# Transformer trunk: gated delta mixing, spatial gating, differential attention, MLP, output

A Trainium2 kernel in Tile, and a series of changes to it. Each change is traced through the code, then its result is given.

`even_mix` runs two streams of work together. The chain (`ahead`, `solve`, `inverse`, `prep`, `step`) carries a delta-rule recurrence over eight systems of 128 tokens, while `fill` supplies projections, gating and output mixing in small units that `pump` counts out between the slots of the chain. TensorE multiplies split fp32 operands into PSUM tags of two slots each, VectorE and ScalarE empty the tiles, these two and GpSimd transform them in SBUF, and DMA keeps intermediates such as `uv_dram` and `z_dram` in DRAM. Large SBUF tiles share single-slot tags such as `A0` to `A5`, so each new tile waits for the last access to the one before it. `Ordered` adds issue-order edges from fill matmuls to chain matmuls three slots back, and the set `made` and the list `closed` guard program order while the kernel is built.

## The inputs

The reference program's inputs, by name, type and shape:

~~~text
x: float32 [1, 1024, 1024]
p: float32 [2, 1, 1024, 256]
ln_mix_e: float32 [1, 1024]
w_in_e: float32 [1, 1024, 3080]
gmlp_v_gain: float32 [1, 512]
gmlp_ws: float32 [1, 4, 128, 128]
gmlp_bs: float32 [1, 4, 128]
gdn_conv: float32 [1, 4, 1536]
gdn_a_log: float32 [1, 4]
gdn_dt_bias: float32 [1, 4]
gdn_out_gain: float32 [1, 128]
w_out_e: float32 [1, 1024, 1024]
ln_mix_o: float32 [1, 1024]
w_qkv_o: float32 [1, 1024, 3072]
attn_q_gain: float32 [1, 64]
attn_k_gain: float32 [1, 64]
diff_lambda: float32 [1, 4, 64]
attn_sub_gain: float32 [1, 128]
w_out_o: float32 [1, 1024, 1024]
ln_mlp: float32 [2, 1024]
w_mlp1: float32 [2, 1024, 4096]
w_mlp2: float32 [2, 4096, 1024]
ln_ple: float32 [2, 1024]
w_ple_gate: float32 [2, 1024, 1024]
w_ple_proj: float32 [2, 256, 1024]
~~~

## The kernel

This version passes the check below. Parts that the changes do not touch are left out, as marked.

~~~python
import functools
import itertools
import math
from contextlib import ExitStack
import concourse.bass as bass
import concourse.tile as tile
from concourse import mybir
from concourse.masks import make_identity
F32 = mybir.dt.float32
F32R = mybir.dt.float32r
AF = mybir.ActivationFunctionType
ALU = mybir.AluOpType
AX = mybir.AxisListType
PSUM = bass.MemoryType.PSUM
DRAM = bass.MemoryType.DRAM
P = 128
D = 1024
S = 1024
KT = D // P
NT = S // P
HT = 512
EPS = 1e-6
TB = 4
RB = 8
AHEAD = 7
WB = 12
EARLY = 3000
LAG = 3
KA = (6, 5)
MARKS = ((64, 50), (192, 144), (223, 168))
TAIL = 220
FILLA, FILLB, FILLC = 40, 64, 48
FILLS = (24, 24, 24, 24, 28, 28, 28, 28)
def f32(ap):
    return ap.bitcast(F32)
class Ordered:
    def __init__(self, tc):
        self.tc, self.engine = tc, tc.nc.tensor
        self.fill = False
        self.start(0)
    def start(self, lag):
        self.lag, self.last, self.before = lag, None, [None] * lag
        self.floor = None
    def slot(self):
        self.before.append(self.last)
    def behind(self, inst, mark):
        self.tc.add_manual_dep(inst.ins, mark, mybir.DependencyInfo(mybir.DependencyClass.NoSync, mybir.DependencyReason.DATA), reason="order of issue")
    def _next(self, inst):
        self.mark = inst.ins.name
        if self.floor:
            self.behind(inst, self.floor)
        if not self.lag:
            return
        if not self.fill:
            self.last = inst.ins
        elif self.before[-self.lag] is not None:
            self.behind(inst, self.before[-self.lag].name)
    def matmul(self, *a, **k):
        self._next(self.engine.matmul(*a, **k))
    def transpose(self, *a, **k):
        self._next(self.engine.transpose(*a, **k))
class Weight:
# ... lines 63 to 78 left out
    def at(self, k, cols=slice(None)):
        return [x[:, k % self.per, cols] for x in self.tiles[k // self.per]]
class Proj:
    def __init__(self, label, srcs, m, units, n, lo_engine=None):
        self.label, self.srcs, self.m, self.units, self.n, self.lo_engine = label, srcs, m, units, n, lo_engine
class Trunk:
    def __init__(self, tc, ctx):
        self.tc, self.nc = tc, tc.nc
        nc = self.nc
        self.cp = ctx.enter_context(tc.tile_pool(name="const", bufs=1))
        self.wp = ctx.enter_context(tc.tile_pool(name="w", bufs=2))
        self.hp = ctx.enter_context(tc.tile_pool(name="hs", bufs=1))
        self.tp = ctx.enter_context(tc.tile_pool(name="tmp", bufs=TB))
        self.sp = ctx.enter_context(tc.tile_pool(name="small", bufs=2))
        self.rp = ctx.enter_context(tc.tile_pool(name="region", bufs=1))
        self.ps = ctx.enter_context(tc.tile_pool(name="ps", bufs=2, space=PSUM))
        self.wide = ("mm",)
        self.dp = ctx.enter_context(tc.tile_pool(name="dram", bufs=1, space=DRAM))
        self.n = self.turn = 0
        self.pe = Ordered(tc)
        self.ident = self.cp.tile([P, P], F32, name="ident")
        make_identity(nc, self.ident)
        self.identr = self.cp.tile([P, P], F32R, name="identr")
        nc.vector.tensor_copy(self.identr, self.ident)
        self.ones = self.cp.tile([P, 1], F32, name="ones")
        nc.vector.memset(self.ones, 1.0)
        self.mhalf = self.cp.tile([P, 8], F32, name="mhalf")
        nc.vector.memset(self.mhalf, -0.5)
        warm = self.cp.tile([P, 1], F32, name="warm")
        nc.scalar.activation(warm, self.ones, AF.Tanh)
        self.hs = [None, None]
    def nm(self, s):
        self.n += 1
        return f"{s}_{self.n}"
    def tmp(self, cols=HT):
        t = self.tp.tile([P, HT], F32, tag="t", name=self.nm("t"))
        return t if cols == HT else t[:, :cols]
    def slot(self, tag, shape, dt=F32, name="s"):
        return self.rp.tile(shape, dt, tag=tag, name=self.nm(name))
    def aux(self, shape, tag, name):
        return self.ps.tile(shape, F32, tag=tag, name=self.nm(name))
    def mm_ps(self):
        self.turn += 1
        return self.aux([P, HT], self.wide[self.turn % len(self.wide)], "mm")
    def aux_ps(self):
        return self.aux([P, HT], "aux", "aux")
    def raw(self, n, m):
        return self.wp.tile([P, n, m], F32, tag="raw", name=self.nm("raw"), bufs=RB)
    def parts(self, raw, lo_engine):
        hi, lo = (self.wp.tile(list(raw.shape), F32R, tag="w", name=self.nm("w"), bufs=WB) for _ in range(2))
        return self.split(raw, hi, lo, lo_engine)
    def weight(self, ap, nk, m, lo_engine=None, per=2):
        w = Weight(self, [(ap, 0)], nk, m, lo_engine, per)
        w.split()
        return w
    def stream(self, projs, first=None):
        def load(j):
            if j < len(projs):
                return Weight(self, projs[j].srcs, KT, projs[j].m, projs[j].lo_engine)
        nxt, later = first or load(0), []
        nxt.split()
        for j, cur in enumerate(projs):
            w, nxt = nxt, load(j + 1)
            for u, after in enumerate(cur.units(w)):
                for f in later:
                    f()
                later = [after] if after else []
                if nxt:
                    nxt.split(min(4, u * 4 // cur.n + 1))
                elif u >= cur.n - 1:
                    while later:
                        later.pop()()
                yield
    def mm3(self, ps, a, b, first, last, more=False):
        mm = functools.partial(self.pe.matmul, skip_group_check=more)
        mm(ps, lhsT=a[0], rhs=b[0], start=first, stop=False)
        mm(ps, lhsT=a[0], rhs=b[1], start=False, stop=False)
        mm(ps, lhsT=a[1], rhs=b[0], start=False, stop=last)
    def new_hs(self):
        self.hs_new = [[None] * KT, [None] * KT]
        self.sqs = [None, None]
        self.r, self.rb = [None, None], [None, None]
    def hs_parts(self, half, k):
        return [self.hp.tile([P, HT], F32R, tag=f"{u}{half}{k}", name=self.nm(u)) for u in ("hi", "lo")]
    def split(self, src, hi, lo, lo_engine=None):
        self.nc.scalar.copy(hi, src)
        (lo_engine or self.nc.vector).tensor_tensor(lo, src, f32(hi), ALU.subtract)
        return hi, lo
# ... lines 167 to 172 left out
    def add_square(self, half, h):
        nc = self.nc
        if self.sqs[half] is None:
            self.sqs[half] = self.sp.tile([P, HT], F32, tag=f"sqs{half}", name=self.nm("sqs"), bufs=1)
# ... lines 177 to 181 left out
    def take_hs(self, half, ms=None, rows=True):
        self.r[half], self.rb[half] = self.rms(half, self.sqs[half], ms, rows)
        self.hs[half] = self.hs_new[half]
    def rms(self, half, sqs, ms=None, rows=True):
        nc = self.nc
        if ms is None:
# ... lines 188 to 190 left out
            ms = self.sp.tile([P, 4], F32, tag="ms", name=self.nm("ms"))
            nc.vector.tensor_scalar(ms, pt[:, 0:4], 1.0 / D, EPS, ALU.mult, ALU.add)
        r = self.sp.tile([P, 4], F32, tag=f"r{half}", name=self.nm("r"))
        nc.gpsimd.tensor_tensor(r, ms, self.mhalf[:, 0:4], ALU.pow)
        rb = None
        if rows:
# ... lines 197 to 199 left out
            rb = self.sp.tile([P, HT], F32, tag=f"rb{half}", name=self.nm("rb"), bufs=1)
            nc.scalar.copy(rb, pb)
        return r, rb
    def mlp(self, x, x_tags, gain, w1, w2, gain_next, h_dram, p):
        nc = self.nc
        NCH = 8
        x11, x21, x12, x22 = x[0][0:4], x[0][4:], x[1][0:4], x[1][4:]
        b11, b21 = self.hs_new[0][0:4], self.hs_new[0][4:]
        def tt(out, a, b, op):
            nc.vector.tensor_tensor(out, a, b, op)
            return out
        def large(tags):
            hi, lo = (self.slot(t, [P, 4, HT], F32R, "t") for t in tags)
            return [(hi[:, k], lo[:, k]) for k in range(4)]
# ... lines 214 to 231 left out
            def make_t1():
                b22.extend(self.split(x22[k], *self.hs_parts(1, 4 + k)) for k in range(4))
                return [self.split(t1s[k], *t) for k, t in enumerate(large((x_tags[0][1], x_tags[1][1])))]
            return t3, t2, make_t4, make_t1
        gd = [[self.dp.tile([2, P, HT], F32, name=self.nm("gd")) for _ in range(NCH)] for _ in range(7)]
        us, g11s, marks = {}, {}, []
        def load(out, src):
            self.pe.behind(nc.sync.dma_start(out, src), marks[-AHEAD])
# ... lines 240 to 255 left out
        def tiles(tags, name):
            return [self.slot(t, [P, HT], F32, name) for t in tags]
        def relu2(g, src):
            nc.scalar.activation(g, src, AF.Relu)
            nc.scalar.activation(g, g, AF.Square)
        def save(n, c, g):
            for i in range(2):
                nc.sync.dma_start(gd[n - 1][c][i], g[i])
        def places(c):
            o = 2 * (c % 2)
            us[c], g11s[c] = tiles((f"c{o}", f"c{o + 1}"), "u"), tiles((f"c{4 + o}", f"c{5 + o}"), "g")
            return us[c], g11s[c]
# ... lines 268 to 277 left out
        def rest(c):
            u, g11 = us.pop(c), g11s.pop(c)
            g12, g21, g22 = (tiles((f"c{8 + 2 * i}", f"c{9 + 2 * i}"), "g") for i in range(3))
            v, g2 = ([self.sp.tile([P, HT], F32, tag=f"{n}{h}", name=self.nm("v"), bufs=1) for n in ("sqs", "rb")] for h in range(2))
# ... lines 282 to 327 left out
        away = {c: self.dp.tile([4, P, HT], F32, name=self.nm("away")) for c in (2, 3)}
# ... lines 329 to 347 left out
        def fetch(h, m):
            for k in range(m, m + 4):
                load(acc[k][h], h_dram[k, :, h * HT : (h + 1) * HT])
        self.new_hs()
        raws, ring = itertools.cycle((0, 1, 4, 5)), itertools.cycle((2, 6, 8, 10))
        NK = 16
        keep = {}
        def kept(half, k):
            return self.hp.tile([P, 1, HT], F32, tag=f"{('hi', 'lo')[k % 2]}{half}{k // 2}", name=self.nm("keep"))
# ... lines 357 to 360 left out
        def left(n, kt):
            def raw():
                return self.raw(1, HT)
# ... lines 364 to 380 left out
            return load2(raw(), int(n == 4), 1, kt)
        def product2(n, ps=None, beside={}):
            new = not ps
            ps = ps or [self.mm_ps() for _ in range(4)]
# ... lines 385 to 400 left out
        def put(m, h):
            self.put_h(m, h, acc[m][h], gain_next[:, m : m + 1])
            self.add_square(h, acc[m][h])
# ... lines 404 to 452 left out
    def weight_p(self, wpj, j):
# ... lines 454 to 460 left out
        return hi, lo
    def ple(self, pT, acc, wg, wpj, gain_next, h_dram):
        nc = self.nc
        gates = []
# ... lines 465 to 499 left out
    def ple_out(self, pT, acc, wg, wpj, out):
        nc = self.nc
        o = out.rearrange("(t p) f -> p t f", p=P)
        rh = self.sp.tile([P, NT], F32, tag="rh", name=self.nm("rh"))
# ... lines 504 to 542 left out
    def load_x(self, rows, half, gain, h_dram):
        nc = self.nc
        ss = self.sp.tile([P, 2, 4], F32, tag="ssx", name=self.nm("ssx"))
# ... lines 546 to 550 left out
        def squares(i, u):
            for t in (2 * u, 2 * u + 1):
                nc.scalar.activation(junk, rows[t][:, i * HT : (i + 1) * HT], AF.Square, accum_out=ss[:, i, t : t + 1])
# ... lines 554 to 570 left out
        ms = self.sp.tile([P, 4], F32, tag="ms", name=self.nm("ms"))
# ... lines 572 to 575 left out
    def attn_consts(self, q_gain, k_gain, lam, sub_gain, lam_init):
        nc, cp = self.nc, self.cp
        qg = cp.tile([P, 1], F32, name="qg")
        kg = cp.tile([P, 1], F32, name="kg")
# ... lines 580 to 583 left out
        sg = cp.tile([P, 1], F32, name="sg")
# ... lines 585 to 591 left out
        e = cp.tile([P, 2], F32, name="lame")
# ... lines 593 to 595 left out
        nl = cp.tile([P, 1], F32, name="nlam")
# ... lines 597 to 599 left out
    def attention(self, w_qkv, w_out, gain_next, h_dram):
        nc = self.nc
        NB = NT
# ... lines 603 to 607 left out
        e2 = self.sp.tile([P, NT], F32, tag="rh", name="e2")
# ... lines 609 to 612 left out
        o_dram = self.dp.tile([8, P, NT, P], F32, name="o_dram")
        def tok(t):
            return t // 4, slice((t % 4) * P, (t % 4 + 1) * P)
        def proj(label, srcs, t2s, evac):
            def units(w):
                for t2 in t2s:
                    ps = self.mm_ps()
                    for i in range(2):
                        h, c = tok(2 * t2 + i)
                        for k in range(KT):
                            self.mm3(ps[:, 256 * i : 256 * (i + 1)], [x[:, c] for x in hs[h][k]], w.at(k), k == 0, k == KT - 1)
                            if k == 3 or (k == 7 and i == 0):
                                yield None
                    yield evac(t2, ps)
            n = 256 // len(srcs)
            return Proj(label, [(ap, i * n) for i, ap in enumerate(srcs)], 256, units, 4 * len(t2s), nc.gpsimd)
        def proj_qk(hd, qk):
            def evac(t2, ps):
# ... lines 631 to 635 left out
                ss = self.sp.tile([P, 2, 4], F32, tag="ss", name=self.nm("ss"))
                nc.vector.tensor_reduce(ss, sq.rearrange("p (t g d) -> p t g d", t=2, g=4), AX.X, ALU.add)
                nc.vector.scalar_tensor_tensor(ss, ss, 1.0 / 64, e2[:, 2 * t2 : 2 * t2 + 2].unsqueeze(2).to_broadcast([P, 2, 4]), ALU.mult, ALU.add)
                f = self.sp.tile([P, 8], F32, tag="ssf", name=self.nm("ssf"))
# ... lines 640 to 692 left out
        class Block:
            def __init__(me, hd, b):
# ... lines 695 to 697 left out
                if b == 0:
                    heads[hd] += [
                        self.sp.tile([P, NB, 2], F32, tag="sums", name=self.nm("sums")),
                        self.sp.tile([P, NB], F32, tag="osq", name=self.nm("osq"))]
                me.sums, me.osq = heads[hd][4:6]
                me.nm = self.sp.tile([P, 2, 2], F32, tag="nm", name=self.nm("nm"))
# ... lines 704 to 720 left out
            def combine(me):
                b, n, sums = me.b, me.n, me.sums
                rs = self.sp.tile([P, 1], F32, tag="rs", name=self.nm("rs"))
# ... lines 724 to 726 left out
            def transpose(me):
                me.aT = []
                for c in range((me.n + HT - 1) // HT):
                    k0, k1 = 4 * c, min(me.b + 1, 4 * c + 4)
                    pt = self.aux([P, HT], "tr", "tr")
                    for k in range(k0, k1):
                        self.pe.transpose(pt[:, (k - k0) * P : (k - k0 + 1) * P], me.lg[0][:, k * P : (k + 1) * P], self.ident)
                    me.aT.append(self.slot(next(aT_tag), [P, HT], F32, "aT"))
                    nc.scalar.copy(me.aT[c][:, : (k1 - k0) * P], pt[:, : (k1 - k0) * P])
            def value(me):
# ... lines 737 to 750 left out
                c0 = self.sp.tile([P, 4], F32, tag="c0", name=self.nm("c0"))
# ... lines 752 to 755 left out
                f = self.sp.tile([P, 4], F32, tag="of", name=self.nm("of"))
# ... lines 757 to 761 left out
        def put_o(hd, hf, o):
# ... lines 763 to 765 left out
            hi = self.hp.tile([P, HT], F32R, tag=f"hi{hf}{hd}", name=self.nm("ohi"))
            lo = self.hp.tile([P, HT], F32R, tag=f"lo{hf}{hd}", name=self.nm("olo"))
# ... lines 768 to 794 left out
        state = [0, 0]
        def pump():
            i = state[0] = state[0] + 1
            for (i0, u0), (i1, u1) in zip(marks, marks[1:]):
                if i0 < i <= i1:
                    want = u0 + (u1 - u0) * (i - i0) / (i1 - i0)
                    while state[1] < want:
                        next(fill)
                        state[1] += 1
            if i > TAIL:
                next(tail, None)
# ... lines 806 to 846 left out
        put_o(7, 1, os[7][1])
    def mix_part(self, h, n, w_out, h_dram):
        nc = self.nc
        cols = slice(h * HT, (h + 1) * HT)
        for m in range(KT):
# ... lines 852 to 861 left out
            nc.sync.dma_start(h_dram[m, :, cols], res)
    def mix_out(self, h, acc, w_out, h_dram, gain_next, k0=0):
        nc = self.nc
        cols = slice(h * HT, (h + 1) * HT)
        n = KT - k0
        wide = 256 if n == KT else 512
        for m in range(KT):
            ml = m % (wide // P)
            if ml == 0:
                w = self.weight(w_out[k0 * P :, m * P : m * P + wide], n, wide, per=512 // wide)
            a = acc(m)
            nc.sync.dma_start(a, h_dram[m, :, cols])
            ps = self.mm_ps()
            for k in range(n):
                if h == 1 and k0 and (m, k) == (6, 0):
                    self.pe.floor = self.rb_mark
                self.mm3(ps, w.at(k, slice(ml * P, (ml + 1) * P)), self.mixed[h][k0 + k], k == 0, k == n - 1)
                self.pe.floor = None
                if k < n - 1:
                    yield
            nc.vector.tensor_tensor(a, a, ps, ALU.add)
            self.add_square(h, a)
            nc.sync.dma_start(h_dram[m, :, cols], a)
            yield
        self.sqs_last = self.sqs[h]
        if h == 0:
            self.rb[0] = self.rms(0, self.sqs[0])[1]
            self.rb_mark = self.pe.mark
            lows = []
            for m in range(KT):
                a = acc(m)
                inst = nc.vector.scalar_tensor_tensor(a, a, gain_next[:, m : m + 1], self.rb[0], ALU.mult, ALU.mult)
                if m > 1:
                    self.pe.behind(inst, lows[m - 2])
                hi, lo = self.hs_new[0][m] = self.hs_parts(0, m)
                nc.scalar.copy(hi, a)
                lows.append(nc.vector.tensor_tensor(lo, a, f32(hi), ALU.subtract).ins.name)
        yield
    def normed(self, a, m, h, gain):
        self.nc.vector.scalar_tensor_tensor(a, a, gain[:, m : m + 1], self.rb[h], ALU.mult, ALU.mult)
        return a
    def even_mix(self, first, rows_of_rest, rest_of_x, w_in, ws, bs, conv, a_log, dt_bias, v_gain, o_gain, masks, w_out, gain_next, h_dram):
        nc = self.nc
        NC = NT
        G = 4
        HD = 128
        mk = self.cp.tile([P, 192], F32, name="mk")
# ... lines 909 to 921 left out
        U, V = carve([P, P], 0), carve([P, P], 0)
# ... lines 923 to 925 left out
        def rt(t):
            return r[t // 4][:, t % 4 : t % 4 + 1]
        aux = self.aux
        def flat(ap):
            return ap.rearrange("p a b -> p (a b)")
        def bc(ap, n, ax=2):
            sh = list(ap.shape)
            sh.insert(ax, n)
            return ap.unsqueeze(ax).to_broadcast(sh)
        z_dram = self.dp.tile([NC, P, 512], F32, name="z_dram")
# ... lines 936 to 941 left out
        gparts = self.cp.tile([P, 2, NC, G], F32R, name="gparts")
# ... lines 943 to 949 left out
        def gates():
            nc.scalar.activation(nea, nea, AF.Exp)
            nc.scalar.activation(hb, ba[:, :, 0:4], AF.Tanh, scale=0.5)
            nc.vector.tensor_scalar(beta, hb, 0.5, 0.5, ALU.mult, ALU.add)
            nc.vector.tensor_scalar(hb, beta, 0.5, None, ALU.mult)
            y, e = small["nbe"], g
            nc.vector.tensor_tensor(y, ba[:, :, 4:8], bc(dtb, NC, 1), ALU.add)
            nc.vector.scalar_tensor_tensor(e, y, -1.0, y, ALU.mult, ALU.min)
            nc.scalar.activation(e, e, AF.Exp)
            nc.scalar.activation(e, e, AF.Ln, bias=self.ones[:, 0:1])
            nc.vector.scalar_tensor_tensor(e, y, 0.0, e, ALU.max, ALU.add)
            nc.vector.scalar_tensor_tensor(g, e, -1.0, bc(nea, NC, 1), ALU.mult, ALU.mult)
            pg = aux([P, 3, NC * G], "aux", "pg")
            for i, ms in enumerate(((U,), (V,), (U, V))):
                for m in ms:
                    self.pe.matmul(pg[:, i], lhsT=m, rhs=flat(g), start=m is ms[0], stop=m is ms[-1])
            nc.scalar.activation(eg.rearrange("p a c h -> p a (c h)"), pg, AF.Exp)
            nc.vector.tensor_copy(flat(gsum), pg[:, 0])
            self.split(flat(gsum), flat(gparts[:, 0]), flat(gparts[:, 1]))
            nc.vector.tensor_scalar(flat(nsum), pg[:, 0], -1.0, None, ALU.mult)
        def spatial_weights():
            wsr = self.tmp().rearrange("p (g t) -> p g t", g=G)
            nc.sync.dma_start(wsr, ws.rearrange("g t s -> t g s"))
            pt = aux([P, G, P], "aux", "pws")
            for i in range(G):
                self.pe.transpose(pt[:, i], wsr[:, i], self.ident)
            nc.vector.tensor_tensor(wT, pt, bc(U, G, 1), ALU.mult)
        qkv_lo, z_lo, uv_lo = nc.vector, nc.vector, nc.vector
        qkv, made = {}, set()
        def proj_qkv(i, j, hfs):
            def units(w):
                for hf in hfs:
                    if (i, hf) not in qkv:
                        qkv[i, hf] = self.slot(f"A{i + 3 * hf}", [P, G, HT], F32, "qkv")
                    first = (i, hf, j) == (1, 0, 0)
                    pss = [self.mm_ps() for _ in range(2)] if first else []
                    for k, ml in itertools.product(range(KT), range(2)) if first else ():
                        self.mm3(pss[ml], w.at(k, slice(ml * P, (ml + 1) * P)), hs_first[k], k == 0, k == KT - 1)
                        if k < KT - 1:
                            yield None
                    for ml in range(2):
                        m = i * 4 + j * 2 + ml
                        ps = pss[ml] if first else self.mm_ps()
                        for k in range(0 if first else KT):
                            self.mm3(ps, w.at(k, slice(ml * P, (ml + 1) * P)), hs[hf][k], k == 0, k == KT - 1)
                            if k < KT - 1:
                                yield None
                        cx = self.slot(f"c{10 + m % 2}", [P, 3 + HT], F32, "cx")
                        if hf:
                            nc.vector.tensor_copy(cx[:, 0:3], tails[:, m])
                        else:
                            nc.vector.memset(cx[:, 0:3], 0.0)
                        nc.vector.tensor_tensor(cx[:, 3:], ps, rb[hf], ALU.mult)
                        if not hf:
                            nc.vector.tensor_copy(tails[:, m], cx[:, HT : HT + 3])
                        y = self.tmp()
                        nc.scalar.activation(y, cx[:, 3:], AF.Copy, scale=conv[:, 3, m : m + 1])
                        for tap in range(3):
                            nc.vector.scalar_tensor_tensor(y, cx[:, tap : tap + HT], conv[:, tap, m : m + 1], y, ALU.mult, ALU.add)
                        th = self.tmp()
                        nc.scalar.activation(th, y, AF.Tanh, scale=0.5)
                        nc.vector.scalar_tensor_tensor(qkv[i, hf][:, m % 4], th, 1.0, y, ALU.add, ALU.mult)
                        made.add((i, hf, m % 4))
                        yield None
            c0 = 1024 + i * 512 + j * 256
            return Proj("qkv", [(w_in[:, c0 : c0 + 256], 0)], 256, units, 16 * len(hfs), qkv_lo)
        def proj_tok(label, w, t2, done):
            wide = w.m > 256
            ps = [] if wide else [self.mm_ps()]
            for i in range(2):
                t = 2 * t2 + i
                c = slice((t % 4) * P, (t % 4 + 1) * P)
                if wide:
                    ps.append(self.mm_ps())
                o = ps[i][:, 0:264] if wide else ps[0][:, 256 * i : 256 * (i + 1)]
                for k in range(KT):
                    self.mm3(o, [x[:, c] for x in hs[t // 4][k]], w.at(k), k == 0, k == KT - 1)
                    if k % 2 and (k < 7 or i == 0):
                        yield None
            yield done(ps if wide else [ps[0][:, 0:256], ps[0][:, 256:512]])
        def proj_z(j):
            def units(w):
                for t2 in range(4):
                    def done(ps):
                        z = self.tmp() if j else self.slot(f"c{2 + t2 % 2}", [P, HT], F32, "z")
                        for i in range(2):
                            if j == 0:
                                nc.vector.tensor_scalar(ba[:, 2 * t2 + i], ps[i][:, 256:264], rt(2 * t2 + i), None, ALU.mult)
                            nc.scalar.activation(z[:, i * 256 : (i + 1) * 256], ps[i][:, 0:256], AF.Copy, scale=rt(2 * t2 + i))
                        th = self.tmp() if j else self.slot(f"c{4 + t2 % 2}", [P, HT], F32, "z")
                        nc.scalar.activation(th, z, AF.Tanh, scale=0.5)
                        nc.vector.scalar_tensor_tensor(z, th, 1.0, z, ALU.add, ALU.mult)
                        nc.gpsimd.tensor_tensor(z.rearrange("p (a d) -> p a d", d=HD), z.rearrange("p (a d) -> p a d", d=HD), bc(og, 4, 1), ALU.mult)
                        nc.sync.dma_start(z_dram[2 * t2 : 2 * t2 + 2, :, j * 256 : (j + 1) * 256].rearrange("t p f -> p t f"), z.rearrange("p (t f) -> p t f", t=2))
                    yield from proj_tok("z", w, t2, done)
                made.add(f"z{j}")
            srcs = [(w_in[:, 2560 + j * 256 : 2816 + j * 256], 0)] + ([(w_in[:, 3072:3080], 256)] if j == 0 else [])
            return Proj("z", srcs, 264 if j == 0 else 256, units, 32, z_lo)
        uv_dram = self.dp.tile([2, NT, P, 512], F32, name="uv_dram")
        def beside(main, side, every):
            for n, x in enumerate(main):
                if n % every == 0:
                    next(side, None)
                yield x
        def proj_uv(col, j):
            def units(w):
                for t2 in range(4):
                    def done(ps):
                        t = self.tmp()
                        for i in range(2):
                            nc.scalar.activation(t[:, 256 * i : 256 * (i + 1)], ps[i], AF.Gelu_apprx_tanh, scale=rt(2 * t2 + i))
                        nc.sync.dma_start(uv_dram[col, 2 * t2 : 2 * t2 + 2, :, j * 256 : (j + 1) * 256].rearrange("t p f -> p t f"), t.rearrange("p (t f) -> p t f", t=2))
                    yield from proj_tok("uv", w, t2, done)
            def last(w):
                yield from beside(units(w), first_gates(), 3)
            c0 = col * 512 + j * 256
            return Proj("uv", [(w_in[:, c0 : c0 + 256], 0)], 256, last if (col, j) == (0, 1) else units, 32, uv_lo)
        guv = {}
        def norm_v(hf):
            assert len(closed) >= 4
            gv = guv[1, hf] = self.slot(("A2", "A0")[hf], [P, 4, 512], F32, "guv")
            vg = self.slot("c10", [P, 512], F32, "vg")
            nc.sync.dma_start(vg, v_gain.partition_broadcast(P))
            for t2 in range(2):
                ts = slice(2 * t2, 2 * t2 + 2)
                nc.sync.dma_start(gv[:, ts], uv_dram[1, 4 * hf + 2 * t2 : 4 * hf + 2 * t2 + 2].rearrange("t p f -> p t f"))
                mean = self.sp.tile([P, 2, G], F32, tag="lmean", name=self.nm("mean"))
                var = self.sp.tile([P, 2, G], F32, tag="lvar", name=self.nm("var"))
                for i in range(2):
                    t = 2 * t2 + i
                    x = gv[:, t].rearrange("p (g d) -> p g d", d=HD)
                    nc.vector.tensor_reduce(mean[:, i], x, AX.X, ALU.add)
                    nc.vector.tensor_scalar(mean[:, i], mean[:, i], 1.0 / HD, None, ALU.mult)
                    nc.gpsimd.tensor_tensor(x, x, bc(mean[:, i], HD), ALU.subtract)
                    sq = self.tmp()
                    nc.scalar.activation(sq, gv[:, t], AF.Square)
                    nc.vector.tensor_reduce(var[:, i], sq.rearrange("p (g d) -> p g d", d=HD), AX.X, ALU.add)
                nc.vector.tensor_scalar(var, var, 1.0 / HD, EPS, ALU.mult, ALU.add)
                rv = self.sp.tile([P, 8], F32, tag="lrv", name=self.nm("rv"))
                nc.gpsimd.tensor_tensor(rv, flat(var), self.mhalf[:, 0:8], ALU.pow)
                for i in range(2):
                    t = 2 * t2 + i
                    x = gv[:, t].rearrange("p (g d) -> p g d", d=HD)
                    nc.vector.tensor_tensor(x, x, bc(rv[:, 4 * i : 4 * i + 4], HD), ALU.mult)
                    nc.gpsimd.tensor_tensor(gv[:, t], gv[:, t], vg, ALU.mult)
        def gate(hf, hs):
            h0, h1 = hs[0] * HD, (hs[-1] + 1) * HD
            if (0, hf) not in guv:
                guv[0, hf] = self.slot(("A1", "A2")[hf], [P, 4, 512], F32, "guv")
            gu, gv = guv[0, hf], guv[1, hf]
            nc.sync.dma_start(gu[:, :, h0:h1], uv_dram[0, 4 * hf : 4 * hf + 4, :, h0:h1].rearrange("t p f -> p t f"))
            yield
            for t in range(4):
                ps = aux([P, G, HD], "aux", "pgm")
                for i in hs:
                    self.pe.matmul(ps[:, i], lhsT=wT[:, i], rhs=gv[:, t, i * HD : (i + 1) * HD], start=True, stop=True)
                for i in hs:
                    a = gu[:, t, i * HD : (i + 1) * HD]
                    nc.vector.scalar_tensor_tensor(a, ps[:, i], bs[:, i : i + 1], a, ALU.add, ALU.mult)
                yield
            for i in hs:
                pt = aux([P, 4, P], "aux", "pab")
                for t in range(4):
                    self.pe.transpose(pt[:, t], gu[:, t, i * HD : (i + 1) * HD], self.ident)
                put_ab(hf, i, pt)
                yield
        def first_gates():
            norm_v(0)
            yield from put_b(0)
            yield from gate(0, (0, 1))
        def second_gates():
            norm_v(1)
            yield from gate(1, range(G))
        def put_ab(hf, k, pt):
            hi = self.hp.tile([P, HT], F32R, tag=f"hi{hf}{k}", name=self.nm("ahi"))
            lo = self.hp.tile([P, HT], F32R, tag=f"lo{hf}{k}", name=self.nm("alo"))
            nc.scalar.copy(hi, flat(pt))
            nc.vector.tensor_tensor(lo, flat(pt), f32(hi), ALU.subtract)
            self.mixed[hf][k] = (hi, lo)
        def put_b(hf):
            assert len(closed) >= 4 * (hf + 1)
            for i in range(G):
                pt = aux([P, 4, P], "aux", "pab")
                for t in range(4):
                    self.pe.transpose(pt[:, t], qkv[0, hf][:, i, t * P : (t + 1) * P], self.ident)
                put_ab(hf, 4 + i, pt)
                yield
        spill = self.dp.tile([NC, 3, P, G * P], F32, name="spill")
        diag = self.dp.tile([NC, G, 4, 32, 32], F32, name="diag")
        solved = self.dp.tile([P, 1024], F32, name="solved")
        nbe = small["nbe"]
        def part(i, c):
# ... lines 1142 to 1144 left out
        def inverse_length(pt, name, sq):
            nc.scalar.activation(sq, pt, AF.Square)
            l2 = self.sp.tile([P, G], F32, tag="l2", name=self.nm("l2"))
            nc.vector.tensor_reduce(l2, sq, AX.X, ALU.add)
            nc.vector.tensor_scalar(l2, l2, 4 * EPS, None, ALU.add)
            rn = self.sp.tile([P, G], F32, tag=name, name=self.nm(name), bufs=3)
            nc.gpsimd.tensor_tensor(rn, l2, self.mhalf[:, 0:G], ALU.pow)
            return rn
        def keep(c, i, t):
            nc.sync.dma_start(spill[c, i], flat(t))
        def fetch(c, i, t):
            nc.sync.dma_start(flat(t), spill[c, i])
            return t
        def ahead(c):
# ... lines 1159 to 1163 left out
            for own, other in ((gsum, 1), (nsum, -1)):
                e = self.slot(("c6", "d0")[c % 2] if other > 0 else f"c{2 + c % 2}", [P, G, P], F32, "dec")
                for h in range(G):
                    nc.scalar.activation(e[:, h], pd[:, h], AF.Exp, scale=-float(other), bias=own[:, c, h : h + 1])
                nc.gpsimd.affine_select(e, e, pattern=[[0, G], [-other, P]], base=0, channel_multiplier=other, compare_op=ALU.is_gt if other > 0 else ALU.is_ge, fill=0.0)
                out.append(e)
            am, du = out
# ... lines 1171 to 1173 left out
            for h in range(G):
                self.pe.transpose(pt[:, h], k[:, h], self.ident)
            rk = inverse_length(pt, "rk", self.slot(f"c{4 + c % 2}", [P, G, HD], F32, "sq"))
            kt = self.slot(f"c{c % 2}", [P, G, HD], F32, "kt")
            for h in range(G):
                nc.scalar.activation(kt[:, h], pt[:, h], AF.Copy, scale=dec[:, c, h : h + 1])
            keep(c, 2, kt)
            sc = self.sp.tile([P, G], F32, tag="sc", name=self.nm("sc"), bufs=3)
# ... lines 1182 to 1212 left out
        def prep(c):
            k, v = part(1, c), part(2, c)
            kt = fetch(c, 2, self.slot(f"c{c % 2}", [P, G, HD], F32, "kt"))
            du = fetch(c, 1, self.slot(f"c{2 + c % 2}", [P, G, P], F32, "dec"))
            pt = aux([P, G, P], "tr", "pv")
# ... lines 1218 to 1225 left out
            for h in range(G):
                self.pe.transpose(pt[:, h], q[:, h], self.ident)
            rq = inverse_length(pt, "rq", self.slot(("d0", "c6")[c % 2], [P, G, HD], F32, "sq"))
            yield
            pp = aux([P, G, P], "aux", "pkq")
# ... lines 1231 to 1288 left out
        def step(c, st):
            xt = ch.pop(c)
            k, kt, vb, nbe, q, qk, rq = mid.pop(c)
            pk = aux([P, G, HD], "sc", "pks")
            for h in range(G):
                self.pe.matmul(pk[:, h], lhsT=k[:, h], rhs=st[:, h], start=True, stop=True)
            for h in range(G):
                nc.vector.scalar_tensor_tensor(vb[:, h], pk[:, h], nbe[:, h : h + 1], vb[:, h], ALU.mult, ALU.add)
            po = aux([P, G, HD], "sc", "po1")
            for h in range(G):
                self.pe.matmul(po[:, h], lhsT=q[:, h], rhs=st[:, h], start=True, stop=True)
            o = q
            nc.vector.tensor_tensor(o, po, bc(ec[:, c], HD), ALU.mult)
            yield
            pv = aux([P, G, HD], "sc", "pvn")
            for h in range(G):
                self.pe.matmul(pv[:, h], lhsT=xt[:, h], rhs=vb[:, h], start=True, stop=True)
# ... lines 1306 to 1308 left out
            if c < NC - 1:
                pu = aux([P, G, HD], "sc", "pst")
                for h in range(G):
                    self.pe.matmul(pu[:, h], lhsT=kt[:, h], rhs=vn[:, h], start=True, stop=True)
                st2 = self.slot(f"c{7 + (c + 1) % 2}", [P, G, HD], F32, "state")
                for h in range(G):
                    nc.vector.scalar_tensor_tensor(st2[:, h], st[:, h], etot[:, c, h : h + 1], pu[:, h], ALU.mult, ALU.add)
                states.append(st2)
            po = aux([P, G, HD], "sc", "po2")
            for h in range(G):
                self.pe.matmul(po[:, h], lhsT=qk[:, h], rhs=vn[:, h], start=True, stop=True)
# ... lines 1320 to 1322 left out
        def emit_out(c, o, vn, rq):
            sq = vn
            nc.scalar.activation(sq, o, AF.Square)
            so = self.sp.tile([P, G], F32, tag="so", name=self.nm("so"))
            nc.vector.tensor_reduce(so, sq, AX.X, ALU.add)
            nc.vector.tensor_tensor(so, so, rq, ALU.mult)
            nc.vector.tensor_tensor(so, so, rq, ALU.mult)
            nc.vector.tensor_scalar(so, so, 1.0 / (HD * HD), EPS, ALU.mult, ALU.add)
            fo = self.sp.tile([P, G], F32, tag="fo", name=self.nm("fo"))
            nc.gpsimd.tensor_tensor(fo, so, self.mhalf[:, 0:G], ALU.pow)
            nc.vector.scalar_tensor_tensor(fo, fo, HD ** -0.5, rq, ALU.mult, ALU.mult)
            for h in range(G):
                nc.scalar.activation(o[:, h], o[:, h], AF.Copy, scale=fo[:, h : h + 1])
            assert "z1" in made
            nc.sync.dma_start(vn, z_dram[c].rearrange("p (h d) -> p h d", d=HD))
            nc.gpsimd.tensor_tensor(o, o, vn, ALU.mult)
            closed.append(c)
        def mixing():
            t = []
            def acc(m):
                if m % 4 == 0 and len(t) == m // 4:
                    t.append(self.slot(("A1", "A0")[m // 4], [P, 4, HT], F32, "acc"))
                return t[m // 4][:, m % 4]
            yield from gate(0, (2, 3))
            self.new_hs()
            side = second_gates()
            yield from beside(self.mix_out(0, acc, w_out, h_dram, gain_next), side, 4)
            for _ in side:
                yield
            self.x0 = [acc(m) for m in range(KT)]
        states = [state]
        fill = itertools.chain(self.stream([
            proj_qkv(1, 0, (0,)), proj_qkv(2, 0, (0,)), proj_qkv(1, 1, (0, 1)), proj_z(0),
            proj_qkv(1, 0, (1,)), proj_qkv(2, 1, (0, 1)),
            proj_uv(1, 0), proj_uv(1, 1), proj_qkv(0, 0, (0,)), proj_qkv(0, 1, (0, 1)),
            proj_z(1), proj_qkv(0, 0, (1,)), proj_qkv(2, 0, (1,)), proj_uv(0, 0), proj_uv(0, 1)], first), mixing())
        closed = []
        outs = []
        done = 0
        def pump(n):
            nonlocal done
            self.pe.fill = True
            while done < n:
                next(fill, None)
                done += 1
                if done % 5 == 0:
                    next(rest_of_x, None)
            self.pe.fill = False
        pump(2)
        self.wide = ("mm", "sc")
        rows_of_rest()
        for t, c in ((U, 0), (V, P), (mk, 2 * P)):
            nc.sync.dma_start(t, masks[:, c : c + t.shape[1]])
        for t, ap in ((dtb, dt_bias), (nea, a_log), (og, o_gain)):
            nc.scalar.dma_start(t, ap.partition_broadcast(P))
        nc.vector.tensor_scalar(og, og, 0.5, None, ALU.mult)
        pump(64)
        for _ in rest_of_x:
            pass
        pump(96)
        gates()
        spatial_weights()
        pump(104)
        def run(g, slot=True):
            with self.tc.high_priority(EARLY):
                end = next(g, 1)
            if not end and slot:
                self.pe.slot()
        def out():
            with self.tc.high_priority(EARLY):
                while outs:
                    emit_out(*outs.pop(0))
        def share(n, slots):
            return [(i + 1) * n // slots - i * n // slots for i in range(slots)]
        SLOTS = ("s", "ip", "s", "i", "p", "si", "ip")
        def chunk(st, inv, front, n, parts=SLOTS):
            gens = dict(s=st, i=inv, p=front)
            for what, units in zip(parts, share(n, len(parts))):
                for g in what:
                    run(gens[g], False)
                self.pe.slot()
                pump(done + units)
        none = iter(())
        self.pe.start(LAG)
        solver = solve()
        systems = [ahead(c) for c in range(NC)]
        for i, n in enumerate(share(FILLA, NC + 1)):
            if i < NC:
                run(systems[i], False)
            if i:
                run(systems[i - 1], False)
            self.pe.slot()
            pump(done + n)
        for n in share(FILLB, 10):
            run(solver, False)
            self.pe.slot()
            pump(done + n)
        run(solver, False)
        self.wide = ("mm",)
        invs = [inverse(c) for c in range(NC)] + [none]
        run(invs[0], False)
        f0 = prep(0)
        chunk(none, invs[0], f0, FILLC, ("ip", "i", "i", "i", ""))
        chunk(none, none, f0, 0, ("p", "p"))
        for c in range(NC):
            run(invs[c + 1], False)
            chunk(step(c, states[c]), invs[c + 1], prep(c + 1) if c + 1 < NC else none, FILLS[c])
            if "z1" in made:
                out()
# ... lines 1432 to 1434 left out
        for _ in fill:
            pass
        for _ in put_b(1):
            pass
def trunk(tc, x, p, ln_mix_e, w_in_e, gmlp_v_gain, gmlp_ws, gmlp_bs, gdn_conv, gdn_a_log, gdn_dt_bias, gdn_out_gain,
          w_out_e, ln_mix_o, w_qkv_o, attn_q_gain, attn_k_gain, diff_lambda, attn_sub_gain, w_out_o, ln_mlp, w_mlp1,
          w_mlp2, ln_ple, w_ple_gate, w_ple_proj, masks, out):
    with ExitStack() as ctx:
        T = Trunk(tc, ctx)
        nc = tc.nc
        h_dram = T.dp.tile([KT, P, S], F32, name="h_dram")
        xs = x[0].rearrange("(h u t p) f -> h u p t f", h=2, u=2, p=P)
        def rows(half):
            tiles = [T.slot(("A1", "A2", "A4", "A5")[2 * half + u], [P, 2, D], F32, "x") for u in range(2)]
            for c in range(2):
                for u in range(2):
                    nc.sync.dma_start(tiles[u][:, :, c * HT : (c + 1) * HT], xs[half, u, :, :, c * HT : (c + 1) * HT])
                if half == 0:
                    first.load()
            return [tiles[t // 2][:, t % 2] for t in range(4)]
        cols = T.cp.tile([P, P], F32, name="cols")
        vr = T.tmp()
        nc.scalar.dma_start(vr[0:8, 0:P], ln_mix_e[0].rearrange("(k p) -> k p", p=P))
        first = Weight(T, [(w_in_e[0][:, 1536:1792], 0)], KT, 256)
        x0 = rows(0)
        pt = T.aux_ps()
# ... lines 1461 to 1465 left out
        T.new_hs()
        for _ in T.load_x(x0, 0, gain[0], h_dram):
            pass
        x1 = []
        def rows_of_rest():
# ... lines 1471 to 1480 left out
            nc.vector.tensor_copy(cols[:, 8:], pt[:, 8:P])
        rest = T.load_x(x1, 1, gain[0], h_dram)
        T.even_mix(first, rows_of_rest, rest, w_in_e[0], gmlp_ws[0], cols[:, 96:100], conv, gdn_a_log[0], gdn_dt_bias[0], gmlp_v_gain[0], gdn_out_gain[0], masks, w_out_e[0], gain[1], h_dram)
        T.attn_consts(attn_q_gain[0], attn_k_gain[0], diff_lambda[0], attn_sub_gain[0], lam_init)
# ... lines 1485 to 1508 left out
_INS = ['x', 'p', 'ln_mix_e', 'w_in_e', 'gmlp_v_gain', 'gmlp_ws', 'gmlp_bs', 'gdn_conv', 'gdn_a_log', 'gdn_dt_bias',
        'gdn_out_gain', 'w_out_e', 'ln_mix_o', 'w_qkv_o', 'attn_q_gain', 'attn_k_gain', 'diff_lambda', 'attn_sub_gain',
        'w_out_o', 'ln_mlp', 'w_mlp1', 'w_mlp2', 'ln_ple', 'w_ple_gate', 'w_ple_proj']
_OUTS = [((1, 1024, 1024), 'float32')]
# ... lines 1513 to 1520 left out
def kernel(**inputs):
# ... lines 1522 to 1528 left out
    for name in _INS + ['masks']:
        a = _np.ascontiguousarray(inputs[name]) if name != 'masks' else _masks()
        arrays[f"in_{name}_dram"] = a
        args.append(nc.dram_tensor(f"in_{name}_dram", a.shape, _mybir.dt.from_np(a.dtype), kind="ExternalInput").ap())
    for i, (shape, dtype) in enumerate(_OUTS):
        dt = _mybir.dt.from_np(_np.dtype(dtype))
        args.append(nc.dram_tensor(f"out_{i}_dram", shape, dt, kind="ExternalOutput").ap())
# ... lines 1536 to 1540 left out
~~~

## The check

Each version is built for the chip and then run in the instruction-level simulator with its race detector on. The run must end, and the outputs must be finite and agree with the reference within bounds. A version can fail by a data race (a PSUM bank conflict among them), a semaphore race, a deadlock, NaN or inf, wrong values, a read of memory that it has not written, or a refusal by the build. The simulator fills memory that was never written with NaN and refuses most reads of bytes that still belong to an earlier tile. Tile gives a tile its slot at its first write; tiles of one tag take their slots in the order in which the code first writes them, while other ready work may be reordered; a deadlock over slots is found when the kernel is built.

## Change 1, to the kernel above

~~~diff
--- before.py
+++ after.py
@@ -29,8 +29,8 @@
 KA = (6, 5)
 MARKS = ((64, 50), (192, 144), (223, 168))
 TAIL = 220
-FILLA, FILLB, FILLC = 40, 64, 48
-FILLS = (24, 24, 24, 24, 28, 28, 28, 28)
+FILLA, FILLB, FILLC = 48, 48, 32
+FILLS = (32, 32, 32, 32, 28, 28, 28, 28)
 def f32(ap):
     return ap.bitcast(F32)
 class Ordered:
@@ -1046,13 +1046,10 @@
             srcs = [(w_in[:, 2560 + j * 256 : 2816 + j * 256], 0)] + ([(w_in[:, 3072:3080], 256)] if j == 0 else [])
             return Proj("z", srcs, 264 if j == 0 else 256, units, 32, z_lo)
         uv_dram = self.dp.tile([2, NT, P, 512], F32, name="uv_dram")
-        def beside(main, side, every):
-            for n, x in enumerate(main):
-                if n % every == 0:
-                    next(side, None)
-                yield x
-        def proj_uv(col, j):
+        def proj_uv(col, j, start=None):
             def units(w):
+                if start:
+                    start()
                 for t2 in range(4):
                     def done(ps):
                         t = self.tmp()
@@ -1060,10 +1057,8 @@
                             nc.scalar.activation(t[:, 256 * i : 256 * (i + 1)], ps[i], AF.Gelu_apprx_tanh, scale=rt(2 * t2 + i))
                         nc.sync.dma_start(uv_dram[col, 2 * t2 : 2 * t2 + 2, :, j * 256 : (j + 1) * 256].rearrange("t p f -> p t f"), t.rearrange("p (t f) -> p t f", t=2))
                     yield from proj_tok("uv", w, t2, done)
-            def last(w):
-                yield from beside(units(w), first_gates(), 3)
             c0 = col * 512 + j * 256
-            return Proj("uv", [(w_in[:, c0 : c0 + 256], 0)], 256, last if (col, j) == (0, 1) else units, 32, uv_lo)
+            return Proj("uv", [(w_in[:, c0 : c0 + 256], 0)], 256, units, 32, uv_lo)
         guv = {}
         def norm_v(hf):
             assert len(closed) >= 4
@@ -1092,34 +1087,23 @@
                     x = gv[:, t].rearrange("p (g d) -> p g d", d=HD)
                     nc.vector.tensor_tensor(x, x, bc(rv[:, 4 * i : 4 * i + 4], HD), ALU.mult)
                     nc.gpsimd.tensor_tensor(gv[:, t], gv[:, t], vg, ALU.mult)
-        def gate(hf, hs):
-            h0, h1 = hs[0] * HD, (hs[-1] + 1) * HD
-            if (0, hf) not in guv:
-                guv[0, hf] = self.slot(("A1", "A2")[hf], [P, 4, 512], F32, "guv")
-            gu, gv = guv[0, hf], guv[1, hf]
-            nc.sync.dma_start(gu[:, :, h0:h1], uv_dram[0, 4 * hf : 4 * hf + 4, :, h0:h1].rearrange("t p f -> p t f"))
-            yield
+        def gate(hf):
+            gu, gv = self.slot(("A1", "A2")[hf], [P, 4, 512], F32, "guv"), guv[1, hf]
+            nc.sync.dma_start(gu, uv_dram[0, 4 * hf : 4 * hf + 4].rearrange("t p f -> p t f"))
             for t in range(4):
-                ps = aux([P, G, HD], "aux", "pgm")
-                for i in hs:
+                ps = self.mm_ps().rearrange("p (g d) -> p g d", d=HD)
+                for i in range(G):
                     self.pe.matmul(ps[:, i], lhsT=wT[:, i], rhs=gv[:, t, i * HD : (i + 1) * HD], start=True, stop=True)
-                for i in hs:
+                for i in range(G):
                     a = gu[:, t, i * HD : (i + 1) * HD]
                     nc.vector.scalar_tensor_tensor(a, ps[:, i], bs[:, i : i + 1], a, ALU.add, ALU.mult)
                 yield
-            for i in hs:
-                pt = aux([P, 4, P], "aux", "pab")
+            for i in range(G):
+                pt = self.mm_ps().rearrange("p (t i) -> p t i", i=P)
                 for t in range(4):
                     self.pe.transpose(pt[:, t], gu[:, t, i * HD : (i + 1) * HD], self.ident)
                 put_ab(hf, i, pt)
                 yield
-        def first_gates():
-            norm_v(0)
-            yield from put_b(0)
-            yield from gate(0, (0, 1))
-        def second_gates():
-            norm_v(1)
-            yield from gate(1, range(G))
         def put_ab(hf, k, pt):
             hi = self.hp.tile([P, HT], F32R, tag=f"hi{hf}{k}", name=self.nm("ahi"))
             lo = self.hp.tile([P, HT], F32R, tag=f"lo{hf}{k}", name=self.nm("alo"))
@@ -1129,7 +1113,7 @@
         def put_b(hf):
             assert len(closed) >= 4 * (hf + 1)
             for i in range(G):
-                pt = aux([P, 4, P], "aux", "pab")
+                pt = self.mm_ps().rearrange("p (t i) -> p t i", i=P)
                 for t in range(4):
                     self.pe.transpose(pt[:, t], qkv[0, hf][:, i, t * P : (t + 1) * P], self.ident)
                 put_ab(hf, 4 + i, pt)
@@ -1343,19 +1327,22 @@
                 if m % 4 == 0 and len(t) == m // 4:
                     t.append(self.slot(("A1", "A0")[m // 4], [P, 4, HT], F32, "acc"))
                 return t[m // 4][:, m % 4]
-            yield from gate(0, (2, 3))
+            yield from gate(0)
+            yield from put_b(0)
+            norm_v(1)
             self.new_hs()
-            side = second_gates()
-            yield from beside(self.mix_out(0, acc, w_out, h_dram, gain_next), side, 4)
-            for _ in side:
-                yield
+            mix = self.mix_out(0, acc, w_out, h_dram, gain_next)
+            yield from itertools.islice(mix, 4 * KT)
+            yield from gate(1)
+            yield from mix
             self.x0 = [acc(m) for m in range(KT)]
         states = [state]
         fill = itertools.chain(self.stream([
             proj_qkv(1, 0, (0,)), proj_qkv(2, 0, (0,)), proj_qkv(1, 1, (0, 1)), proj_z(0),
             proj_qkv(1, 0, (1,)), proj_qkv(2, 1, (0, 1)),
-            proj_uv(1, 0), proj_uv(1, 1), proj_qkv(0, 0, (0,)), proj_qkv(0, 1, (0, 1)),
-            proj_z(1), proj_qkv(0, 0, (1,)), proj_qkv(2, 0, (1,)), proj_uv(0, 0), proj_uv(0, 1)], first), mixing())
+            proj_uv(1, 0), proj_qkv(0, 0, (0,)), proj_qkv(0, 1, (0, 1)),
+            proj_z(1), proj_qkv(0, 0, (1,)), proj_qkv(2, 0, (1,)), proj_uv(1, 1), proj_uv(0, 0),
+            proj_uv(0, 1, lambda: norm_v(0))], first), mixing())
         closed = []
         outs = []
         done = 0
@@ -1382,7 +1369,6 @@
         pump(96)
         gates()
         spatial_weights()
-        pump(104)
         def run(g, slot=True):
             with self.tc.high_priority(EARLY):
                 end = next(g, 1)
~~~

The change moves the gating work out of the side generators into `mixing`, starts `norm_v(0)` with the last `proj_uv`, takes PSUM from `mm_ps`, and reorders and recounts the fill units. Two things are to be checked: whether `closed` and `made` hold the entries needed whenever a unit asserts or reads them, and whether `A0`, `A1` and `A2` are each fully read before their next tile's first write.

Each `proj_qkv` half gives 16 units, and each `proj_z` or `proj_uv` gives 32. Half-1 keys end at unit 112, and `ahead(4)` first runs at 96 + 21 = 117. `prep(0)` has turns at 192, 224 and 224. Half-0 values end at 128 and queries at 208; the kernel above gives that first turn at 208, before any query unit, so queries belong to later turns. Half-1 queries and values end at 272 and 288, and `prep(4)` starts past 320. `"z1"` enters `made` at call 257, so `out()` runs after chunks 1, 2 and 3. `closed` has four entries at 352, and call 353 starts `norm_v(0)`.

Systems 0 to 3 are then finished with `A1` and `A2`. `gate(0)` fills `A1` from call 385, after both halves of `uv_dram[0]`, and ends at 392. `put_b(0)` reads `A0` at 393 to 396; call 397 writes `A0` through `norm_v(1)` and `A1` through `acc(0)`. `islice(mix, 4 * KT)` stops after `m` = 3, so `acc(4)` asks for `A0` only after `gate(1)` has read it. Each tag's reads precede its next first write.

Verdict: it passes the check.

Result: the version passed the check.

## Change 2, on top of change 1

~~~diff
--- before.py
+++ after.py
@@ -1113,7 +1113,7 @@
         def put_b(hf):
             assert len(closed) >= 4 * (hf + 1)
             for i in range(G):
-                pt = self.mm_ps().rearrange("p (t i) -> p t i", i=P)
+                pt = aux([P, 4, P], "aux", "pab")
                 for t in range(4):
                     self.pe.transpose(pt[:, t], qkv[0, hf][:, i, t * P : (t + 1) * P], self.ident)
                 put_ab(hf, 4 + i, pt)
~~~

The change makes `put_b` take its PSUM tile `pt` from the `aux` tag instead of from `mm_ps`. Two things are to be checked: whether every `aux` tile of the chunk chain and of `put_b` can be released before a later one needs its slot, given the order imposed by `Ordered`, and whether the `mm` tiles still rotate safely with these requests gone.

`put_b` fills `pt` with four transposes, and `put_ab` reads it twice before the `yield`. The source `qkv[0, 0]` was completed by `emit_out` for systems 0 to 3. The destinations, tags `hi04` to `hi07` and `lo04` to `lo07`, last held half-0 activations, whose final reader is `proj_uv(0, 1)` at `t2` = 1, unit 368; `put_b(0)` takes units 393 to 396. `Ordered` puts fill matmuls and transposes behind chain ones from `LAG` = 3 slots back, again earlier code. Each `pt` is thus released by earlier code alone, one slot at a time. If the chain holds both `aux` slots, it must free one before its own next `aux` request, without needing `pt`; `pt` takes that slot and returns it. No circle closes. `put_b(1)` comes after `for _ in fill`.

From `invs` on, `self.wide` is `("mm",)`, so `turn` picks no other tag during `put_b(0)`. The last `pt` of `gate(0)` is read out before its `yield` at 392, and `mix_out` requests its first `ps` at 397. No `mm` tile is open across the units that stopped using the tag.

Verdict: it passes the check.

Result: the version passed the check.

## Change 3, on top of change 1

~~~diff
--- before.py
+++ after.py
@@ -1062,7 +1062,7 @@
         guv = {}
         def norm_v(hf):
             assert len(closed) >= 4
-            gv = guv[1, hf] = self.slot(("A2", "A0")[hf], [P, 4, 512], F32, "guv")
+            gu, gv = guv[hf] = [self.slot(t, [P, 4, 512], F32, "guv") for t in (("A1", "A2"), ("A2", "A0"))[hf]]
             vg = self.slot("c10", [P, 512], F32, "vg")
             nc.sync.dma_start(vg, v_gain.partition_broadcast(P))
             for t2 in range(2):
@@ -1088,8 +1088,7 @@
                     nc.vector.tensor_tensor(x, x, bc(rv[:, 4 * i : 4 * i + 4], HD), ALU.mult)
                     nc.gpsimd.tensor_tensor(gv[:, t], gv[:, t], vg, ALU.mult)
         def gate(hf):
-            gu, gv = self.slot(("A1", "A2")[hf], [P, 4, 512], F32, "guv"), guv[1, hf]
-            nc.sync.dma_start(gu, uv_dram[0, 4 * hf : 4 * hf + 4].rearrange("t p f -> p t f"))
+            gu, gv = guv[hf]
             for t in range(4):
                 ps = self.mm_ps().rearrange("p (g d) -> p g d", d=HD)
                 for i in range(G):
~~~

The change creates both `gu` and `gv` in `norm_v`, keeps them in `guv[hf]`, and reduces the opening of `gate` to a lookup of that pair. Two things are to be checked: whether the previous tiles of `A1` and `A2` are finished when the new ones take their slots, and whether `gu` holds the rows of `uv_dram[0]` before `scalar_tensor_tensor` in `gate` reads it.

A tile takes its slot at its first write. `gv` is first written by the DMA from `uv_dram[1]` in `norm_v`, under `assert len(closed) >= 4`, so systems 0 to 3 are done with the half-0 values in `A2`. `qkv[1, 0]`, the half-0 keys, sits in `A1` by `f"A{i + 3 * hf}"`, and its readers are the same four systems. The earlier tiles are finished; for `gu`, however, `norm_v` holds only the `slot` call and no write.

In `gate(0)` the first instruction that touches `gu` is `nc.vector.scalar_tensor_tensor(a, ps[:, i], bs[:, i : i + 1], a, ALU.add, ALU.mult)` at `t` = 0, `i` = 0, with `a` = `gu[:, 0, 0:128]`. It takes `a` as input as well as output, so the read comes before any write. The DMA from `uv_dram[0]` is gone, and no other printed line fills `gu`.

The bytes under that operand still belong to the earlier tile `qkv[1, 0]`. The simulator refuses the read; a chip would multiply by stale data. `gate(1)` has the same gap on `A2` but comes later.

Verdict: it reads memory that it has not written, or goes out of bounds.

Result: the version read memory that it had not written, or went out of bounds.

~~~text
RuntimeError: Attempt to read data for sbuf tensor guv_620_3966 (id: 482) accessed memory that's potentially conflicting with
  - qkv_59_258 (line 117, 
~~~

## Change 4, on top of change 1

~~~diff
--- before.py
+++ after.py
@@ -1062,12 +1062,13 @@
         guv = {}
         def norm_v(hf):
             assert len(closed) >= 4
-            gv = guv[1, hf] = self.slot(("A2", "A0")[hf], [P, 4, 512], F32, "guv")
+            gu, gv = guv[hf] = [self.slot(t, [P, 4, 512], F32, "guv") for t in (("A1", "A2"), ("A2", "A0"))[hf]]
             vg = self.slot("c10", [P, 512], F32, "vg")
             nc.sync.dma_start(vg, v_gain.partition_broadcast(P))
             for t2 in range(2):
                 ts = slice(2 * t2, 2 * t2 + 2)
-                nc.sync.dma_start(gv[:, ts], uv_dram[1, 4 * hf + 2 * t2 : 4 * hf + 2 * t2 + 2].rearrange("t p f -> p t f"))
+                for col, g in ((1, gv), (0, gu)):
+                    nc.sync.dma_start(g[:, ts], uv_dram[col, 4 * hf + 2 * t2 : 4 * hf + 2 * t2 + 2].rearrange("t p f -> p t f"))
                 mean = self.sp.tile([P, 2, G], F32, tag="lmean", name=self.nm("mean"))
                 var = self.sp.tile([P, 2, G], F32, tag="lvar", name=self.nm("var"))
                 for i in range(2):
@@ -1088,8 +1089,7 @@
                     nc.vector.tensor_tensor(x, x, bc(rv[:, 4 * i : 4 * i + 4], HD), ALU.mult)
                     nc.gpsimd.tensor_tensor(gv[:, t], gv[:, t], vg, ALU.mult)
         def gate(hf):
-            gu, gv = self.slot(("A1", "A2")[hf], [P, 4, 512], F32, "guv"), guv[1, hf]
-            nc.sync.dma_start(gu, uv_dram[0, 4 * hf : 4 * hf + 4].rearrange("t p f -> p t f"))
+            gu, gv = guv[hf]
             for t in range(4):
                 ps = self.mm_ps().rearrange("p (g d) -> p g d", d=HD)
                 for i in range(G):
~~~

The change creates `gu` together with `gv` in `norm_v` and loads both there from `uv_dram`, so that `gate` only looks them up. Two things are to be checked: whether all columns of `uv_dram[0]` that `norm_v` loads are stored by `proj_uv` before each call, and whether the earlier tiles of `A1` and `A2` have had their last reads when `gu` is first written.

`proj_uv(0, j)` stores columns `j * 256 : (j + 1) * 256` of `uv_dram[0]`, in its `done` for each `t2`. `proj_uv(0, 0)` takes units 321 to 352, so columns 0 to 255 are stored by then. `norm_v(0)` is the `start` of `proj_uv(0, 1)`: `start()` stands before the `for t2` loop, so it runs in call 353, before any `done` of that projection. Columns 256 to 511 are stored in units 353 to 384.

The new loop loads `uv_dram[0, 0:2]` and then `uv_dram[0, 2:4]` with all 512 columns into `gu`. No store of the upper 256 columns precedes these loads in the code, so there is no read-after-write edge to wait on; the later stores are ordered behind the loads instead. Half of what the first of these loads takes is DRAM never written, which is NaN.

For the tags, `closed` has four entries, so the half-0 keys in `A1` and values in `A2` have had their readers, and that place holds. The break is in the source: `norm_v(0)` loads NaN into `gu`.

Verdict: it produces NaN or inf.

Result: the version produced NaN or inf.

~~~text
NonfiniteError: uv_dram_234 has 65536 nan elements, 50%
~~~

## Change 5, on top of change 1

~~~diff
--- before.py
+++ after.py
@@ -29,8 +29,8 @@
 KA = (6, 5)
 MARKS = ((64, 50), (192, 144), (223, 168))
 TAIL = 220
-FILLA, FILLB, FILLC = 48, 48, 32
-FILLS = (32, 32, 32, 32, 28, 28, 28, 28)
+FILLA, FILLB, FILLC = 40, 64, 48
+FILLS = (24, 24, 24, 24, 28, 28, 28, 28)
 def f32(ap):
     return ap.bitcast(F32)
 class Ordered:
~~~

The change sets `FILLA`, `FILLB`, `FILLC` and `FILLS` to other unit counts, leaving the order of the projections and the absence of `pump(104)` as they are. Two things are to be checked: whether the `qkv` parts that each `ahead(c)` and `prep(c)` reads have been produced by then, and whether `closed` has four entries when the last `proj_uv` starts `norm_v(0)`.

From `pump(96)` the totals become 136 after `FILLA`, 200 after `FILLB` and 248 after `FILLC`. `share(40, 9)` has issued 17 units before `ahead(4)`, so it first runs at 113, and the half-1 keys end at unit 112. `prep(0)` has its first turn at 200 and two more at 248. Half-0 values end at 128 and queries at 208; the version it starts from gives that first turn at 192, when query heads 2 and 3 do not exist, so queries are read in the later turns. `prep(4)` belongs to chunk 3, which starts at 320, and half-1 queries and values end at 272 and 288. Every part is written before its reader.

Chunks 0 to 3 end at 272, 296, 320 and 344. `proj_z(1)` ends at unit 256 and adds `"z1"` in call 257, so `out()` runs after each of these chunks. `closed` thus holds four entries at 344. `norm_v(0)` runs in call 353, inside chunk 4, which goes from 344 to 372. Its assert is met, and `for _ in fill` drains what the smaller counts leave over.

Verdict: it passes the check.

Result: the version passed the check.

## Change 6, to the kernel above

~~~diff
--- before.py
+++ after.py
@@ -1107,8 +1107,8 @@
                     a = gu[:, t, i * HD : (i + 1) * HD]
                     nc.vector.scalar_tensor_tensor(a, ps[:, i], bs[:, i : i + 1], a, ALU.add, ALU.mult)
                 yield
-            for i in hs:
-                pt = aux([P, 4, P], "aux", "pab")
+            for i in range(G):
+                pt = self.mm_ps().rearrange("p (t i) -> p t i", i=P)
                 for t in range(4):
                     self.pe.transpose(pt[:, t], gu[:, t, i * HD : (i + 1) * HD], self.ident)
                 put_ab(hf, i, pt)
~~~

The change makes the transpose loop of `gate` run over all `G` heads instead of `hs`, with its PSUM tile taken from `mm_ps` instead of the `aux` tag. Two things are to be checked: whether the `mm` slots suffice while a projection or `mix_out` keeps its own `ps` open across yields, and whether `gu` is loaded and gated for every transposed head at each call.

For `proj_uv`, `proj_tok` holds one `mm` tile through the eight units of a `t2`, and `mix_out` holds one through the eight units of an `m`. A `pt` in `gate` is filled by four transposes and read out by `put_ab` before the `yield`. Beside `proj_uv(0, 1)` this falls at `n` = 27 and 30; the half-0 activations that `put_ab` replaces are last read before `n` = 16. Beside `mix_out` it falls at `n` = 20, 24, 28 and 32, after the whole stream. One open `ps` and one short-lived `pt` fit the two slots.

`gate(0, (0, 1))` loads only columns 0 to 255. `beside` advances `first_gates` at `n` = 0, 3, …, 30, which is 11 times: four yields of `put_b`, one after the load, four for `t`, then `i` = 0 and 1. The generator is never resumed, so heads 2 and 3 are not transposed there. `gate(0, (2, 3))` loads and gates those heads, then transposes all four; heads 0 and 1 keep their gated values, because gating still loops over `hs`. `mixed[0][0]` and `mixed[0][1]` are rebuilt with equal contents before `mix_out` reads them.

Verdict: it passes the check.

Result: the version passed the check.
